# A change to a kernel

A Trainium2 kernel in Tile. Each change is traced through the code before it is run; then its result is given, and at the end why.

## The inputs

From the reference program:

~~~python
D_MODEL = 1024
BATCH = 1
SEQ = 512
DEPTH = 2
DEC_BATCH = 1
DEC_SEQ = 256
PAST_LEN = 128
GRID_W = 64
CHUNK = 128
A_WIDTH = D_MODEL // 2
A_GROUPS = 4
A_GROUP_DIM = A_WIDTH // A_GROUPS
NA_HEADS = 8
NA_HEAD_DIM = (D_MODEL - A_WIDTH) // NA_HEADS
NA_WIDTH = NA_HEADS * NA_HEAD_DIM
NA_KH_MAX = 8
NA_KW = 16
DIFF_HEADS = 8
DIFF_HEAD_DIM = D_MODEL // DIFF_HEADS // 2
DIFF_WIDTH = DIFF_HEADS * 2 * DIFF_HEAD_DIM
D_FF = 4 * D_MODEL
Q_BLOCK = 128
LN_EPS = 1e-5
DEEPNORM_ALPHA = (2 * DEPTH) ** 0.25
DEEPNORM_BETA = (8 * DEPTH) ** -0.25
kernel_name = "hybrid_gmlp_natten_diffattn_encoder"
_first_inputs = setup_inputs
_narrow_inputs = setup_inputs
~~~

The reference program's inputs, by name, type and shape:

~~~text
x_prompt: float32 [1, 512, 1024]
x_sample: float32 [1, 256, 1024]
l0_w_in: float32 [1024, 2560]
l0_w_out: float32 [1024, 1024]
l0_gate_ln_g: float32 [512]
l0_gate_ln_b: float32 [512]
l0_w_spatial: float32 [4, 128, 128]
l0_b_spatial: float32 [4, 128]
l0_na_rpb: float32 [8, 15, 31]
l0_ln1_g: float32 [1024]
l0_ln1_b: float32 [1024]
l0_w_ff1: float32 [1024, 4096]
l0_w_ff2: float32 [4096, 1024]
l0_ln2_g: float32 [1024]
l0_ln2_b: float32 [1024]
l1_w_in: float32 [1024, 3072]
l1_w_out: float32 [1024, 1024]
l1_lambda_q1: float32 [64]
l1_lambda_k1: float32 [64]
l1_lambda_q2: float32 [64]
l1_lambda_k2: float32 [64]
l1_subln_g: float32 [128]
l1_ln1_g: float32 [1024]
l1_ln1_b: float32 [1024]
l1_w_ff1: float32 [1024, 4096]
l1_w_ff2: float32 [4096, 1024]
l1_ln2_g: float32 [1024]
l1_ln2_b: float32 [1024]
~~~

## The kernel

This version passes the check below. Parts that the changes do not touch are left out, as marked.

~~~python
import math
from contextlib import ExitStack
import numpy as np
import concourse.bass as bass
import concourse.tile as tile
from concourse import mybir
from concourse.masks import make_identity
F32 = mybir.dt.float32
F32R = mybir.dt.float32r
AF = mybir.ActivationFunctionType
ALU = mybir.AluOpType
P = 128
D = 1024
NK = 8
NP, NS = 512, 256
NT = NP + NS
TT = NT // P
SPANS = [(0, 384), (384, 768)]
THIRDS = [(0, 256), (256, 512), (512, 768)]
NHEAD = 8
DH = 64
GRID_W = 64
KW = 16
RPB_R, RPB_C = 15, 31
BLK = (16, 32)
ROWS = (8, 4)
ROWLEN = (64, 128)
PAD = (17, 48)
RPB_ROWS = (15, 7)
DFF = 4096
EPS = 1e-5
ALPHA = 4.0 ** 0.25
LAM_INIT = 0.8 - 0.6 * math.exp(-0.3)
BIG = 1e30
HALVES = ((slice(0, DH), slice(DH, P)), (slice(DH, P), slice(0, DH)))
def flat(*lists):
    return [q for l in lists for q in l]
def weave(main, fill, held=0, free=0, lead=1.0, pre=0, ready=lambda fn: True):
    total_m, total_f = sum(c for c, _ in main), sum(c for c, _ in fill)
    done, i = 0.0, 0
    used = 0.0
    while used < pre and i < len(fill):
        used += fill[i][0]
        fill[i][1]()
        i += 1
    for n, (c, fn) in enumerate(main):
        fn()
        done += c
        while i < (len(fill) if n + 1 >= held else min(free, len(fill))) and used * total_m < done * total_f * lead and ready(fill[i][1]):
            used += fill[i][0]
            fill[i][1]()
            i += 1
    for _, fn in fill[i:]:
        fn()
def run(jobs):
    for _, fn in jobs:
        fn()
class Trunk:
    def __init__(self, ctx, tc, a, outs):
        self.ctx, self.tc, self.nc, self.a, self.outs = ctx, tc, tc.nc, a, outs
        nc = self.nc
        keep = ctx.enter_context(tc.tile_pool(name="keep", bufs=1))
        self.keep = keep
        self.psum = ctx.enter_context(
            tc.tile_pool(name="psum", bufs=1, space=bass.MemoryType.PSUM))
        self.small = ctx.enter_context(tc.tile_pool(name="small", bufs=1))
        self.wpool = ctx.enter_context(tc.tile_pool(name="wpool", bufs=1))
        self.xH = keep.tile([P, NK, NT], F32R, name="xh")
        self.xL = keep.tile([P, NK, NT], F32R, name="xl")
        self.nat = [keep.tile([P, D], F32, name=f"nat{t}") for t in range(TT)]
        self.ones = keep.tile([P, P], F32, name="ones")
        nc.vector.memset(self.ones, 1.0 / P)
        self.ident = keep.tile([P, P], F32, name="ident")
        make_identity(nc, self.ident)
        self.eps = keep.tile([P, 1], F32, name="eps")
        nc.vector.memset(self.eps, EPS)
        self.inv = keep.tile([P, 1], F32, name="inv")
        nc.vector.memset(self.inv, -1.0 / D)
        self.half = keep.tile([P, 1], F32, name="half")
# ... lines 80 to 84 left out
        self.hpool = ctx.enter_context(tc.tile_pool(name="hscr", bufs=1, space=bass.MemoryType.DRAM))
        self.edge = ctx.enter_context(tc.tile_pool(name="edge", bufs=1, side="right"))
        self.edge.tile([P, 8], F32, name="edge")
    def uid(self, s):
        self.n += 1
        return f"{s}{self.ph}_{self.n}"
    def bank(self, tag="ps"):
        return self.psum.tile([P, 512], F32, tag=tag, name=self.uid(tag), bufs={"ps": 3, "pa": 5}[tag])
    def warm(self, n):
        ps = self.bank("pa")[:, :P]
        for _ in range(n):
            self.nc.tensor.matmul(ps, self.ones, self.ones, start=True, stop=True)
    def stat(self, w=1):
        return self.small.tile([P, w], F32, tag=f"st{w}", name=self.uid("st"), bufs=20)
    def tok(self, t):
        return slice(t * P, (t + 1) * P)
    def mm3(self, ps, lh, ll, rh, rl, start, stop, more=False):
        kw = dict(skip_group_check=True) if more else {}
        mm = self.nc.tensor.matmul
        mm(ps, lh, rh, start=start, stop=False, **kw)
        mm(ps, lh, rl, start=False, stop=False, **kw)
        mm(ps, ll, rh, start=False, stop=stop, **kw)
    def split(self, src, hi, lo):
        self.nc.scalar.copy(hi, src)
        self.nc.vector.tensor_sub(lo, src, hi.bitcast(F32))
    def weights(self, src, pool=None, spare=False, parts=1, between=None):
        nc = self.nc
        raw = self.wpool.tile([P, D], F32, tag="raw", name=self.uid("raw"), bufs=3)
        if pool is None:
            hi, lo = [self.wpool.tile([P, D], F32R, tag="w", name=self.uid(n), bufs=8) for n in ("wh", "wl")]
        else:
            hi, lo = [pool.tile([P, D], F32R, tag="w2", name=self.uid(n)) for n in ("wh", "wl")]
        for i in range(parts):
            cs = slice(i * D // parts, (i + 1) * D // parts)
            nc.sync.dma_start(raw[:, cs], src[:, cs])
            nc.scalar.copy(hi[:, cs], raw[:, cs])
            (nc.gpsimd if spare else nc.vector).tensor_tensor(lo[:, cs], raw[:, cs], hi[:, cs].bitcast(F32), op=ALU.subtract)
            if between and i == 0:
                between()
        return hi, lo
    def proj_span(self, ws, a, b, evac, step=1):
        box = {}
        def q(k0):
            def f():
                if k0 == 0:
                    box["ps"] = self.bank()[:, :b - a]
                for k in range(k0, k0 + step):
                    wh, wl = [w[:, k * P:(k + 1) * P] for w in ws()]
                    self.mm3(box["ps"], wh, wl, self.xH[:, k, a:b], self.xL[:, k, a:b], k == 0, k == NK - 1)
                if k0 + step == NK:
                    evac(box["ps"], a, b)
            return f
        return [(1.28 * (b - a) * step, q(k)) for k in range(0, NK, step)]
    def row(self, t, vec, n=D):
        self.nc.sync.dma_start(t, bass.AP(tensor=vec.tensor, offset=vec.offset, ap=[[0, P], [1, n]]))
    def col(self, vec, name):
        t = self.keep.tile([P, 1], F32, name=name)
        self.nc.sync.dma_start(t, bass.AP(tensor=vec.tensor, offset=vec.offset, ap=[[1, P], [1, 1]]))
        return t
    def power(self, var, scale=1.0):
        ve, rs = self.stat(), self.stat()
        self.nc.vector.tensor_scalar(ve, var, scale, EPS, op0=ALU.mult, op1=ALU.add)
        self.pow = self.nc.gpsimd.tensor_tensor(rs, ve, self.half, op=ALU.pow)
        return rs
    def gate_norm(self, ps, xs, junk, g, b):
        nc = self.nc
        means, rs = [], []
        for p, x in zip(ps, xs):
            sm = self.stat()
            means.append(self.stat())
            nc.scalar.activation(x, p, AF.Gelu_apprx_tanh, accum_out=sm)
            nc.vector.tensor_scalar(means[-1], sm, -1.0 / 512, None, op0=ALU.mult)
        for x, mean, p in zip(xs, means, ps[:4] + [junk(), junk()]):
            sq = self.stat()
            nc.scalar.activation(p, x, AF.Square, bias=mean, scale=1.0, accum_out=sq)
            rs.append(self.power(sq, 1.0 / 512))
        for x, mean, r in zip(xs, means, rs):
            nc.vector.scalar_tensor_tensor(x, x, mean, g, op0=ALU.add, op1=ALU.mult)
            nc.vector.scalar_tensor_tensor(x, x, r, b, op0=ALU.mult, op1=ALU.add)
            yield
    def norm(self, x, sums, junk, g, b):
        nc = self.nc
        mean, sq = self.stat(), self.stat()
        nc.vector.scalar_tensor_tensor(mean, sums[0], sums[1], self.inv, op0=ALU.add, op1=ALU.mult)
        nc.scalar.activation(junk, x, AF.Square, bias=mean, scale=1.0, accum_out=sq)
        rs = self.power(sq, 1.0 / D)
        nc.vector.scalar_tensor_tensor(x, x, mean, g, op0=ALU.add, op1=ALU.mult)
        nc.vector.scalar_tensor_tensor(x, x, rs, b, op0=ALU.mult, op1=ALU.add)
    def last_norm(self, x, sums, part, g, b, junk, dst):
        nc = self.nc
        first, sq1 = part
# ... lines 176 to 187 left out
        for h in (one, two):
            nc.vector.scalar_tensor_tensor(x[:, h], x[:, h], rs, b[:, h], op0=ALU.mult, op1=ALU.add)
            nc.sync.dma_start(dst[:, h], x[:, h])
    def first_half(self, x, total, junk):
        mean, sq = self.stat(), self.stat()
        self.nc.vector.tensor_scalar(mean, total, -2.0 / D, None, op0=ALU.mult)
        self.nc.scalar.activation(junk[:, :512], x[:, :512], AF.Square, bias=mean, scale=1.0, accum_out=sq)
        return mean, sq
    def turn(self, t):
        nc = self.nc
        cs = self.tok(t)
        def q(i):
            def f():
                ps = self.bank("pa")
                for j in range(4):
                    k = 4 * i + j
                    nc.tensor.transpose(ps[:, j * P:(j + 1) * P], self.nat[t][:, k * P:(k + 1) * P], self.ident)
                self.split(ps.rearrange("p (k c) -> p k c", c=P),
                           self.xH[:, 4 * i:4 * i + 4, cs], self.xL[:, 4 * i:4 * i + 4, cs])
            return f
        return [(440, q(i)) for i in range(2)]
    def nat_group(self, ws, act, t, nh, first, total=None):
        nc = self.nc
        cs = slice(nh * 512, nh * 512 + 512)
        ps = self.bank()
# ... lines 213 to 221 left out
        else:
            nc.vector.scalar_tensor_tensor(x, ps, 1.0, x, op0=ALU.mult, op1=ALU.add, accum_out=total)
    def nat_quanta(self, ws, n, act, first):
        return [(656 * n, lambda t=t, nh=nh: self.nat_group(ws, act, t, nh, first))
                for t in range(TT) for nh in range(2)]
    def nat_last(self, ws, act, gb, junk, lag=2, out=False):
        nc = self.nc
        g, b = gb
# ... lines 230 to 252 left out
    def load_gb(self, pool, tag, g, b):
        out = []
        for v in (g, b):
            out.append(pool.tile([P, D], F32, tag=tag, name=self.uid("gb")))
            self.row(out[-1], v)
        return out
    def after_norm(self, jobs):
        left = TT - len(self.turns)
        for i, (a, b) in enumerate(THIRDS):
            while left < 2 * i + 2:
                run(self.turns.pop(0))
                left += 1
            for ws, spans in jobs:
                run(spans(a, b))
                if self.turns:
                    run(self.turns.pop(0))
                    left += 1
    def lazy(self, fn):
        box = []
        def get():
            if not box:
                box.append(fn())
            return box[0]
        return get
    def softmax_part(self, ps, bneg, pool, width):
        nc = self.nc
        p = pool.tile([P, self.pw], F32, tag="p", name=self.uid("p"))[:, :width]
        mn, sm, r = self.stat(), self.stat(), self.stat()
        nc.vector.tensor_tensor_reduce(out=p, in0=ps, in1=bneg, scale=1.0, scalar=3e38,
                                       op0=ALU.add, op1=ALU.min, accum_out=mn)
        nc.scalar.activation(p, p, AF.Exp, bias=mn, scale=-1.0, accum_out=sm)
        nc.vector.reciprocal(r, sm)
        return p, r, sm
    def keys(self, t):
        if t >= 4:
            return 0, 2, 4
        return (self.first[t], self.count[t], 0) if self.near else (0, 4, 0)
    def attention(self, pl, prob, values, emit):
# ... lines 291 to 294 left out
        def s(t):
            def f():
                p[t] = prob(t)
            return f
        def tr(t):
            def f():
                if "pt" not in box:
                    box["pt"] = [pl.tile([P, offs[-1]], F32R, tag="pt", name=self.uid("pt")) for _ in range(2)]
                    box["st"] = [pl.tile([P, 2, NS], F32R, tag="sp", name=self.uid("sp")) for _ in range(2)]
# ... lines 304 to 341 left out
        S = [(self.cost_s * (self.cost_r if t >= 4 else self.keys(t)[1] / 4) + (self.cost_x if t == 2 else 0), s(t))
             for t in range(TT)]
        T = [(self.cost_t * self.keys(t)[1], tr(t)) for t in range(TT)]
        V = [(1800 if self.near else 2600, pv(True)), (660 if self.near else 990, pv(False))]
        return S, T, V
    @staticmethod
    def runs(steps):
        out, i = [], 0
        while i < len(steps):
            j = i + 1
            while j < len(steps) and (j == i + 1 or steps[j] - steps[j - 1] == steps[i + 1] - steps[i]):
                j += 1
            out.append((i, j))
            i = j
        return out
    def qk_job(self, pool, src, scale, out, spare=False, stack=False):
        nc = self.nc
        ws = self.lazy(lambda: self.weights(src, spare=spare))
        def evac(ps, a, b):
            if "t" not in out:
                out["t"] = pool().tile([P, 2, NT], F32R, tag="h", name=self.uid("qk"))
            hi, lo = out["t"][:, 0, a:b], out["t"][:, 1, a:b]
            if stack:
                assert scale is not None or self.scored >= (3 if a == 0 else 5)
                for n, (own, other) in enumerate(HALVES):
                    hi = out["t"][own, n, a:b]
                    nc.scalar.activation(hi, ps[own], AF.Copy, scale=scale or 1.0)
                    if scale is None:
                        nc.scalar.copy(out["t"][other, n, a:b], ps[own])
                    else:
                        nc.vector.scalar_tensor_tensor(out["t"][other, n, a:b], ps[own], scale, hi.bitcast(F32),
                                                       op0=ALU.mult, op1=ALU.subtract)
                if scale is None:
                    for n, (own, _) in enumerate(HALVES):
                        nc.vector.tensor_sub(self.kl[own, n, a:b], ps[own], out["t"][own, n, a:b].bitcast(F32))
            elif scale is None:
                self.split(ps, hi, lo)
            else:
                nc.scalar.activation(hi, ps, AF.Copy, scale=scale)
                nc.vector.scalar_tensor_tensor(lo, ps, scale, hi.bitcast(F32), op0=ALU.mult, op1=ALU.subtract)
        def quanta(a, b):
            qs = self.proj_span(ws, a, b, evac)
            if stack and scale is None:
                qs[-1][1].after = 3 if a == 0 else 5
            return qs
        return ws, quanta
    def key_lows(self, pool):
        self.scored = TT
        self.kl = pool.tile([P, 2, NT], F32R, tag="kl", name=self.uid("kl"))
        for n, (_, other) in enumerate(HALVES):
            self.nc.gpsimd.memset(self.kl[other, n, :].bitcast(F32), 0.0)
    def v_job(self, pool, src, out, stack=False):
        ws = self.lazy(lambda: [self.weights(src[i]) for i in range(2)])
        def q(t, k0):
            def f():
                cs = self.tok(t)
                if "v" not in out:
                    if stack:
                        v = out["v"] = pool().tile([P, TT, 4, 2 * DH], F32R, tag="v", name=self.uid("v"))
                        out["parts"] = [v[:, :, :, s] for s in (slice(0, DH), slice(DH, 2 * DH))]
                    else:
                        out["v"] = [pool().tile([P, TT, 256], F32R, tag="v", name=self.uid("v")) for _ in range(2)]
# ... lines 404 to 409 left out
                if k0 == 4:
                    if stack:
                        self.split(out["ps"].rearrange("p (h d) -> p h d", d=DH), *[v[:, t] for v in out["parts"]])
                    else:
                        self.split(out["ps"], out["v"][0][:, t, :], out["v"][1][:, t, :])
            return f
        return ws, [(1320, q(t, k0)) for t in range(TT) for k0 in (0, 4)]
    def o_job(self, src, tiles, first):
        ws = self.lazy(lambda: [self.weights(s) for s in src])
        return ws, self.nat_quanta(ws, len(src), self.act_h(tiles), first)
    def act_h(self, tiles):
        return lambda j, t: (tiles()[j][:, 0, self.tok(t)], tiles()[j][:, 1, self.tok(t)])
    def fillers(self, per_unit):
        jobs = [(u, j) for u, js in enumerate(per_unit) for j in js]
        out = [[] for _ in per_unit]
        for i, (u, (ws, quanta)) in enumerate(jobs):
            if i == 0:
                out[u].append((0, ws))
            if i + 1 < len(jobs):
                out[u].append((0, jobs[i + 1][1][0]))
            out[u] += flat(*[quanta(a, b) for a, b in SPANS]) if callable(quanta) else quanta
        return out
    def pipeline(self, mains, fills, wait, lag=2):
        carry = []
        for u, (S, T, V) in enumerate(mains):
            main = S[:lag] + carry
            held = len(main)
            for t in range(lag, TT):
                main += [S[t], T[t - lag]]
            carry = T[TT - lag:] + V
            if u == len(mains) - 1:
                main += [(wait, fn) for _, fn in T[TT - lag:]]
                carry = V
            weave(main, fills[u], held, 12, 1.08 if self.near else 1.04, (1500 if self.near else 3600) if u else 0,
                  lambda fn: self.scored >= getattr(fn, "after", 0))
        run(carry)
    def side(self, name, side, bufs):
        guard = self.tc.tile_pool(name=name, bufs=1, side=side, reuse_waits="tile")
        m = guard.__enter__()
        class Side:
            tags = set(bufs)
            def tile(s, shape, dt, tag, name):
                return m.tile(shape, dt, tag=tag, name=name, bufs=bufs[tag])
            def end(s):
                guard.__exit__(None, None, None)
        return Side()
    @staticmethod
    def both(left, right):
        class Both:
            def tile(s, shape, dt, tag, name):
                return (right if tag in right.tags else left).tile(shape, dt, tag, name)
        return Both()
    def mix0(self, ahead):
        nc, a = self.nc, self.a
        left = self.side("m0l", "left", dict(h=9))
        right = self.side("m0r", "right", dict(v=1, p=4, pt=2, sp=2, tb=1, b=1, mk=1, kl=1))
        pl = self.both(left, right)
        qs, ks, vs = [{} for _ in range(4)], [{} for _ in range(4)], [{} for _ in range(2)]
        aT, bT = [], []
        def qjob(p):
            return self.qk_job(lambda: pl, a["wf0"][4 + p], -0.125, qs[p], stack=True)
        def kjob(p):
            return self.qk_job(lambda: pl, a["wf0"][8 + p], None, ks[p], stack=True)
        def vjob(g):
            return self.v_job(lambda: pl, a["wva0"][g], vs[g], True)
        def ojob(i, n, tiles, first):
            return self.o_job([a["wo0"][i + j] for j in range(n)], tiles, first)
        us = {}
        def ujob(g):
            ws = self.lazy(lambda: self.weights(a["wf0"][g]))
            def evac(ps, c, d):
                u = us[g, c] = pl.tile([P, 512], F32, tag="p", name=self.uid("u"))[:, :d - c]
                self.gelu = nc.scalar.activation(u, ps, AF.Gelu_apprx_tanh)
            return ws, flat(self.proj_span(ws, 0, NP, evac), self.proj_span(ws, NP, NT, evac))
        def mixed(g, sample):
            base, n, nb, w = (NP, 2, 2, 64) if sample else (0, 4, 4, 32)
            if not sample:
                aT.append(pl.tile([P, 2, NT], F32R, tag="h", name=self.uid("aT")))
            at = aT[g]
            cs = slice(base, base + n * P)
            mp = self.bank("pa")[:, :n * P]
            gs = slice((4 * sample + g) * P, (4 * sample + g + 1) * P)
            for j in range(n):
                i = 4 * sample + j
                nc.tensor.matmul(mp[:, j * P:(j + 1) * P], vc[i // 3][:, i % 3, g * P:(g + 1) * P],
                                 wsb[:, gs], start=True, stop=True)
            mx = pl.tile([P, 512], F32, tag="p", name=self.uid("mx"))[:, :n * P]
            bb = bsb[:, gs].rearrange("p (b s) -> p b s", s=w)[:, :, None, :].to_broadcast([P, nb, n, w])
            nc.vector.tensor_add(mx.rearrange("p (b t s) -> p b t s", t=n, s=w),
                                 mp.rearrange("p (t b s) -> p b t s", b=nb, s=w), bb)
            nc.vector.tensor_mul(mx, mx, us[g, base])
            self.split(mx, at[:, 0, cs], at[:, 1, cs])
        per = [[qjob(0), kjob(0)], [ujob(0)], [ujob(1)], [ujob(2)], [ujob(3)]]
        oA = ojob(2, 2, lambda: aT[2:4], False)
        per += [[vjob(0)], [qjob(1), kjob(1)], [ojob(0, 2, lambda: aT[:2], True)], [qjob(2), kjob(2)],
                [vjob(1)], [qjob(3), kjob(3)], [(oA[0], oA[1][:6])], [(oA[0], oA[1][6:])]]
        last = self.lazy(lambda: [self.weights(a["wo0"][4 + j], spare=True) for j in range(4)])
        fills = self.fillers(per)
        self.ph = "V"
        self.near, self.first, self.count, self.pw = True, (0, 0, 1, 2), (2, 3, 3, 2), 512
        self.warm(8)
        vps = [self.bank("pa" if t < 4 else "ps") for t in range(TT)]
        for k in range(NK):
            if k == 3:
                scratch, stores = self.na_rows(pl)
            if k == 6:
                for dst, src in stores:
                    nc.sync.dma_start(dst, src)
            xr = pl.tile([P, NT], F32, tag="h", name=self.uid("xr"))
            def ask():
                for c, d in SPANS if k == 0 else [(0, NT)]:
                    nc.sync.dma_start(xr[:, c:d], a["xt"][k][:, c:d])
                if k == 0:
                    c, d = SPANS[0]
                    self.split(xr[:, c:d], self.xH[:, 0, c:d], self.xL[:, 0, c:d])
# ... lines 525 to 530 left out
            wh, wl = [w[:, (k % 2) * 512:(k % 2) * 512 + 512] for w in ws]
            for t in range(TT):
                cs = self.tok(t)
                self.mm3(vps[t], self.xH[:, k, cs], self.xL[:, k, cs], wh, wl, k == 0, k == NK - 1)
# ... lines 535 to 539 left out
        gates = pl.tile([P, 3, 512], F32, tag="h", name="gates")
        gg, gb = gates[:, 0, :], gates[:, 1, :]
        self.row(gg, a["gate_g"], 512)
        self.row(gb, a["gate_b"], 512)
        wsb, bsb = [pl.tile([P, 1024], F32, tag="pt", name=n) for n in ("wsb", "bsb")]
        nc.sync.dma_start(wsb, a["wsp"])
        self.row(bsb, a["bsp"], 1024)
        for ws, _ in per[3]:
            ws()
        self.na_copies(scratch, 1)
        vg, vc = [[pl.tile([P, 3, 512], F32, tag="h", name=f"{n}{h}") for h in range(2)] for n in ("vg", "vc")]
        gated = self.gate_norm(vps, [vg[i // 3][:, i % 3, :] for i in range(TT)],
                               lambda: pl.tile([P, 512], F32, tag="p", name=self.uid("junk")), gg, gb)
        for i, _ in enumerate(gated):
            base, n, w = (0, 4, 32) if i < 4 else (4, 2, 64)
            j = i - base
            for t in range(base, base + n):
                nc.sync.dma_start(vc[t // 3][j * w:(j + 1) * w, t % 3, :],
                                  vg[i // 3][(t - base) * w:(t - base + 1) * w, i % 3, :])
        for ws, _ in per[4]:
# ... lines 560 to 563 left out
        with self.tc.high_priority(200):
            run(fills[0])
        for g in range(4):
            run(fills[1 + g])
            if g == 3:
                for t in range(TT):
                    nc.sync.dma_start(self.nat[t], a["x"][self.tok(t), :])
            mixed(g, 0)
# ... lines 572 to 575 left out
        with self.tc.issue_after(load.ins):
            self.constants(pl)
        fills[-1].insert(len(fills[-1]) * 2 // 3, (0, last))
        mains = []
        self.pw = 384
        for h in range(8):
            mains.append(self.na_unit(pl, h, qs, ks, vs, bT, tables))
        self.pipeline(mains, fills[5:], 1170)
        right.end()
        ahead()
        self.ph = "O0"
        gb = self.load_gb(pl, "h", a["ln10_g"], a["ln10_b"])
        self.nat_last(last, self.act_h(lambda: bT), gb,
                      lambda: pl.tile([P, D], F32, tag="h", name=self.uid("junk")), 3)
        left.end()
    def na_unit(self, pl, h, qs, ks, vs, bT, tables):
        nc = self.nc
        pr, n = divmod(h, 2)
        rows = slice(n * DH, n * DH + DH)
        box, raws = {}, self.raws
        self.cost_s, self.cost_r, self.cost_x, self.cost_t = 560, 0.62, 600, 122
        def prob(t):
            if t == 0:
                self.ph = f"N{h}"
                box["bn"] = self.na_table(pl, tables, raws[h])
            if t == 3 and h + 1 < NHEAD:
                raws.append(self.na_load(pl, tables, h + 1))
            self.scored = t
            k0, c, base = self.keys(t)
            cs, keys = self.tok(t), slice((base + k0) * P, (base + k0 + c) * P)
            q, k = qs[pr]["t"], ks[pr]["t"]
            s = self.bank("pa")[:, :c * P]
            nc.tensor.matmul(s, q[:, n, cs], k[:, n, keys], start=True, stop=False)
            nc.tensor.matmul(s, q[:, n, cs], self.kl[:, n, keys], start=False, stop=True)
            p, r, _ = self.softmax_part(s, box["bn"][t], pl, c * P)
            nc.scalar.activation(p, p, AF.Copy, scale=r)
            return p
        def values():
            return vs[pr // 2]["v"][:, :, h % 4]
        def emit(o, cs):
            if len(bT) == pr:
                bT.append(pl.tile([P, 2, NT], F32R, tag="h", name=self.uid("bT")))
            x = pl.tile([P, 512], F32, tag="p", name=self.uid("x"))[rows, :cs.stop - cs.start]
            nc.scalar.copy(x, o[HALVES[n][1]])
            nc.vector.tensor_add(x, o[rows], x)
            self.split(x, bT[pr][rows, 0, cs], bT[pr][rows, 1, cs])
        return self.attention(pl, prob, values, emit)
    def na_rows(self, pl):
        nc, a = self.nc, self.a
        dp = self.ctx.enter_context(self.tc.tile_pool(name="scr", bufs=1, space=bass.MemoryType.DRAM))
        scratch, stores = [], []
        for s in range(2):
            w, rows, rl = BLK[s], ROWS[s], ROWLEN[s]
            n = RPB_ROWS[s] * rl
            sm = pl.tile([P, n], F32, tag=("b", "h")[s], name=self.uid("rpb"))[:NHEAD, :]
# ... lines 631 to 635 left out
            base = dp.tile([NHEAD, n], F32, name=f"rpbp{s}")
            stores.append((base, sm))
            step = rows * rl + w
            scratch.append((base, dp.tile([NHEAD, P * step + w], F32, name=f"rpbs{s}"), step))
        return scratch, stores
    def na_masks(self, pl):
        nc, a = self.nc, self.a
        mk = pl.tile([P, 256], F32, tag="mk", name="mk")
        tmp = pl.tile([P, 512], F32, tag="p", name="mtmp")
        cols = self.keep.tile([P, 6], F32, name="cols")
        masks, at = {}, 0
        for s in range(2):
            w, rows, rl = BLK[s], ROWS[s], ROWLEN[s]
            cl, lo, hi = [cols[:, 3 * s + i:3 * s + i + 1] for i in range(3)]
            nc.sync.dma_start(cl, bass.AP(tensor=a["col"].tensor, offset=a["col"].offset + s * P, ap=[[1, P], [1, 1]]))
            nc.vector.tensor_scalar(lo, cl, float(w - 8), None, op0=ALU.add)
            nc.vector.tensor_scalar(hi, cl, float(w + 8), None, op0=ALU.add)
            X = tmp[:, s * 256:s * 256 + 3 * w]
            nc.gpsimd.iota(X, pattern=[[1, 3 * w]], base=0, channel_multiplier=0, allow_small_or_imprecise_dtypes=True)
            edge = tmp[:, s * 256 + 128:s * 256 + 130]
            nc.vector.tensor_scalar(edge[:, 0:1], hi, float(w + 16), None, op0=ALU.max)
            nc.vector.tensor_scalar(edge[:, 1:2], lo, float(16 if s == 0 else 48), None, op0=ALU.min)
            nb = 4 if s == 0 else 2
            kinds = [("first", 0, w, 2 * w, lo, edge[:, 0:1])]
            if s == 0:
                kinds.append(("mid", 1, 0, 3 * w, lo, hi))
            kinds.append(("last", nb - 1, 0, 2 * w, edge[:, 1:2], hi))
            for kind, t, x0, n, l, h in kinds:
                m, v = mk[:, at:at + n], tmp[:, s * 256 + 136:s * 256 + 136 + n]
                at += n
                nc.vector.tensor_scalar(m, X[:, x0:x0 + n], l, BIG, op0=ALU.is_lt, op1=ALU.mult)
                nc.vector.tensor_scalar(v, X[:, x0:x0 + n], h, BIG, op0=ALU.is_ge, op1=ALU.mult)
                nc.vector.tensor_add(m, m, v)
                masks[4 * s + t] = (m, x0, n)
        masks[2] = masks[1]
        return masks
    def na_copies(self, scratch, s):
        w, rows, rl = BLK[s], ROWS[s], ROWLEN[s]
        base, sc, step = scratch[s]
        for r in range(rows):
            self.nc.sync.dma_start(
                bass.AP(tensor=sc.tensor, offset=sc.offset + r * w * step,
                        ap=[[P * step + w, NHEAD], [step + 1, w], [1, rows * rl]]),
                bass.AP(tensor=base.tensor, offset=base.offset + (rows - 1 - r) * rl,
                        ap=[[RPB_ROWS[s] * rl, NHEAD], [0, w], [1, rows * rl]]))
    def na_load(self, pl, tables, h):
        raw = pl.tile([P, 768], F32, tag="tb", name=self.uid("tb"))
        for s in range(2):
            w, rows, rl = BLK[s], ROWS[s], ROWLEN[s]
            _, sc, step = tables[1][s]
            first = h * (P * step + w) + PAD[s] - 1 - (0 if s == 0 else 16)
            self.nc.sync.dma_start(
                raw[:, 384 * s:384 * s + 384].rearrange("p (i x) -> p i x", x=3 * w),
                bass.AP(tensor=sc.tensor, offset=sc.offset + first, ap=[[step, P], [rl, rows], [1, 3 * w]]))
        return raw
    def na_table(self, pl, tables, raw):
        nc = self.nc
        masks = tables[0]
        bn = pl.tile([P, 1408], F32, tag="b", name=self.uid("bn"))
        out, at = [None] * TT, 0
        for s in range(2):
            w, rows = BLK[s], ROWS[s]
            rv = raw[:, 384 * s:384 * s + 384].rearrange("p (i x) -> p i x", x=3 * w)
            for t in ((0, 1, 3) if s == 0 else (4, 5)):
# ... lines 700 to 710 left out
    SEQ = ("P1", "P5", "P6", "P3", "P7", "P2", "P4")
    BANK = {"P1": "a", "P6": "a", "P7": "a", "P4": "a", "P5": "d", "P3": "d", "P2": "b"}
    def fturn(self, t, box):
        nc = self.nc
        cs, c1 = self.tok(t), self.tok(t % 3)
# ... lines 716 to 718 left out
        def move(src, dh, dl):
            ps = self.bank("pa")
            for j in range(4):
                self.nc.tensor.transpose(ps[:, j * P:(j + 1) * P], src[:, j * P:(j + 1) * P], self.ident)
            self.split(ps.rearrange("p (k c) -> p k c", c=P), dh, dl)
        def main(i, src):
            ks = slice(4 * i, 4 * i + 4)
            move(src, self.xH[:, ks, cs], self.xL[:, ks, cs])
        def extra(i, src):
            xh, xl = box["x"]
            move(src, xh[:, i, :, c1], xl[:, i, :, c1])
        def t1():
            d = box[t] = self.wpool.tile([P, D], F32, tag="raw", name=self.uid("td"), bufs=3)
            nc.vector.tensor_sub(d[:, lo], x[:, lo], y[:, lo])
            main(0, d[:, lo])
        def t3():
            d = box[t][:, hi]
            nc.vector.tensor_sub(d, x[:, hi], x[:, lo])
            extra(1, d)
        def t2():
            d = box[t]
            nc.vector.tensor_sub(d[:, lo], x[:, hi], d[:, lo])
            extra(0, d[:, lo])
        def t4():
            d = box[t]
            nc.vector.tensor_sub(d[:, lo], y[:, hi], d[:, lo])
            extra(2, d[:, lo])
# ... lines 746 to 750 left out
    def operand(self, src, pool=None):
        if pool is None:
            w = self.wpool.tile([P, 2, 512], F32R, tag="w", name=self.uid("wh"), bufs=8)
        else:
            w = pool.tile([P, 2, 512], F32R, tag="w2", name=self.uid("wh"))
        self.split(src, w[:, 0, :], w[:, 1, :])
        return w[:, 0, :], w[:, 1, :]
    def ffn(self, layer, ahead=None):
# ... lines 759 to 761 left out
        NPAIR, EARLY, SUPER = 16, 3, [tuple(range(8)), tuple(range(8, 14))]
# ... lines 763 to 767 left out
        for p in range(EARLY):
            raw = self.wpool.tile([P, D], F32, tag="raw", name=self.uid("raw"), bufs=3)
# ... lines 770 to 774 left out
        tile = lambda tag, shape, dt=F32, pool=left: pool.tile(shape, dt, tag=tag, name=self.uid(tag))
        raws, F, hs, right = {}, {}, {}, []
        xh, xl = [tile(n, [P, 3, 4, 384], F32R) for n in ("xh", "xl")]
        box["x"] = xh, xl
        def load(p):
            if p < NPAIR:
                if p > 1:
                    raws[p] = tile("rw", [P, 8, 512])
                nc.sync.dma_start(raws[p][:, 2:6, :].rearrange("p (j h) c -> p j (h c)", j=2),
                                  w1[2 * p:2 * p + 2].rearrange("j p c -> p j c"))
# ... lines 785 to 790 left out
        hd = [self.hpool.tile([len(g), 7, P, 384], F32, name=f"hd{layer}{i}") for i, g in enumerate(SUPER + [(14, 15)])]
        one, two = slice(0, 384), slice(384, 768)
        X = {"P1": (0, one), "P2": (4, one), "P3": (4, two), "P5": (0, two), "P6": 0, "P7": 1, "P4": 2}
# ... lines 794 to 803 left out
        HAVE = {("P1",): 2, ("P5", "P6"): slice(0, 7, 6), ("P3", "P7"): slice(1, 8, 6), ("P2", "P4"): slice(3, 6, 2), ("P4",): 5}
        used, at = [0], [0]
        def summed(p):
            r = raws[p]
            nc.vector.tensor_tensor(r[:, 0], r[:, 4], r[:, 5], op=add)
            nc.vector.tensor_tensor(r[:, 6:8], r[:, 0:4:2], r[:, 2:6:2], op=sub)
            nc.vector.tensor_tensor(r[:, 1], r[:, 3], r[:, 6], op=sub)
        def prepare(upto=len(groups)):
            while at[0] < upto:
# ... lines 813 to 822 left out
                else:
                    h, l = [self.wpool.tile([P, 2, 512], F32R, tag="w", name=self.uid(n), bufs=8) for n in ("wh", "wl")]
# ... lines 825 to 852 left out
        def squared(p, x, src, dst):
            nc.scalar.activation(x, src, AF.Relu)
            nc.scalar.activation(dst, x, AF.Square)
        def first(p):
            f = F[p]
            if p not in hs:
                hs[p] = tile("hs", [P, 8, 384], pool=right[0])
            squared(p, f["t1"], f["t1"], hs[p][:, 0 if p >= 14 else 4])
            if "s1" in f:
                third(p)
        def third(p):
            h = hs[p]
            if p < 14:
                nc.vector.tensor_tensor(h[:, 2:4], h[:, 1:5:3], h[:, 4:8:3], op=sub)
# ... lines 867 to 897 left out
        def store(p):
            s = 0 if p < 8 else 1 if p < 14 else 2
            n = 7 if p < 14 else 4
            nc.sync.dma_start(hd[s][p - (0, 8, 14)[s], :n].rearrange("o p c -> p o c"), hs[p][:, :n])
        turns = self.turns
        self.turns = []
        T = {t: [fn for _, fn in q] for t, q in zip((3, 4, 5), turns)}
# ... lines 905 to 940 left out
    def quarter(self, t, w2, p, i, j):
        first = w2[2 * p + i]
        self.nc.sync.dma_start(t, bass.AP(tensor=first.tensor, offset=first.offset + 512 * j,
                                          ap=[[D, P], [2 * P * D, 2], [1, 512]]))
        return t
    def heads(self, layer, w2):
        self.ph = f"G{layer}0"
        return [self.quarter(self.wpool.tile([P, 2, 512], F32, tag="raw", name=self.uid("raw"), bufs=3), w2, 2 * c, 0, 0)
                for c in range(3)]
    def second(self, layer, left, right, SUPER, hd, w2, ahead, store, heads):
# ... lines 951 to 954 left out
        tile = lambda tag, shape, dt=F32, pool=left: pool.tile(shape, dt, tag=tag, name=self.uid(tag))
        W = [P, 2, 512]
        X = {(0, c): t for c, t in enumerate(heads)}
        Y, Z, V = {}, {}, {}
        SLOT = {"P1": 4, "P5": 1, "P6": 2, "P3": 6, "P7": 3, "P2": 5, "P4": 0}
# ... lines 960 to 962 left out
        def weight(s, n, c):
            p = SUPER[s][2 * c]
            if n == "P1" and (s, c) not in X:
                X[s, c] = self.quarter(tile("gx", W), w2, p, 0, 0)
            elif n == "P5":
                Y[s, c] = self.quarter(tile("gy", W), w2, p, 0, 1)
            elif n == "P6":
                Z[s, c] = self.quarter(tile("gz", W, pool=right), w2, p, 1, 1)
            elif n == "P2":
                V[s, c] = self.quarter(tile("gz", W, pool=right), w2, p, 1, 0)
        def hidden(s, n, c):
            hin[s, n, c] = tile("hi", [P, 2, 384])
            nc.sync.dma_start(hin[s, n, c], hd[s][2 * c:2 * c + 2, SLOT[n]].rearrange("j p c -> p j c"))
        def fetch(i):
            if i < len(units):
                weight(*units[i])
                hidden(*units[i])
        def halves(x):
            q = tile("hq", [P, 2, 768], F32R)
            self.split(x.rearrange("p j c -> p (j c)"), q[:, 0], q[:, 1])
            return q
        def prepare(i):
# ... lines 985 to 1002 left out
            w = [self.wpool.tile(W, F32R, tag="w", name=self.uid(v), bufs=8) for v in ("wh", "wl")]
# ... lines 1004 to 1027 left out
        def heavy(j, pool, tag):
            raw = self.wpool.tile([P, D], F32, tag="raw", name=self.uid("raw"), bufs=3)
            nc.sync.dma_start(raw, w2[28 + j])
            hi, lo = [tile(tag, [P, D], F32R, pool=pool) for _ in range(2)]
            self.split(raw, hi, lo)
            return hi, lo
# ... lines 1034 to 1039 left out
        right = self.side(f"g{layer}r", "right", dict(gz=4, gb=3))
        self.quarter(X[0, 3], w2, SUPER[0][6], 0, 0)
        self.quarter(Y[0, 0], w2, SUPER[0][0], 0, 1)
        LEAD, AHEAD = 3, 6
# ... lines 1044 to 1065 left out
        def act(j, t):
            return [hq[j][:, i, self.tok(t)] for i in range(2)]
        if ahead:
            ahead()
        gb = self.load_gb(right, "gb", a[f"ln2{layer}_g"], a[f"ln2{layer}_b"])
        self.turning = self.turn
        self.nat_last(lambda: ws, act, gb, lambda: right.tile([P, D], F32, tag="gb", name=self.uid("junk")), 2, ahead is None)
# ... lines 1073 to 1075 left out
    def mix1(self, ahead):
# ... lines 1077 to 1080 left out
        def unit(h):
# ... lines 1082 to 1105 left out
            def values():
                return [v[:, :, (h % 2) * P:(h % 2) * P + P] for v in vs[h // 2]["v"]]
            def emit(o, cs):
                if len(aT) == h:
                    aT.append(pl.tile([P, 2, NT], F32R, tag="h", name=self.uid("aT")))
                out = aT[h]
                w = cs.stop - cs.start
                sq = pl.tile([P, 512], F32, tag="p", name=self.uid("sq"))[:, :w]
                nc.scalar.activation(sq, o, AF.Square)
                def rms():
                    ms = self.bank("pa")[:, :w]
                    nc.tensor.matmul(ms, ones, sq, start=True, stop=True)
                    nc.scalar.activation(sq, ms, AF.Ln, bias=self.eps, scale=1.0)
                    nc.scalar.activation(sq, sq, AF.Exp, scale=-0.5)
                    nc.vector.tensor_mul(sq, o, sq)
                    nc.scalar.activation(out[:, 0, cs], sq, AF.Copy, scale=gcol)
                    nc.vector.scalar_tensor_tensor(out[:, 1, cs], sq, gcol, out[:, 0, cs].bitcast(F32),
                                                   op0=ALU.mult, op1=ALU.subtract)
                pend.append(rms)
            return self.attention(pl, prob, values, emit)
        def qjob(h):
            return self.qk_job(lambda: pl, a["wf1"][h], -0.125, qs[h], False, True)
        def kjob(h):
            return self.qk_job(lambda: pl, a["wf1"][8 + h], None, ks[h], False, True)
        def vjob(g):
            return self.v_job(lambda: pl, a["wva1"][g], vs[g])
        def ojob(g):
            return self.o_job([a["wo1"][2 * g + j] for j in range(2)], lambda: aT[2 * g:2 * g + 2], g == 0)
        lead = [qjob(0), kjob(0), qjob(1)]
        per = []
        for h in range(8):
# ... lines 1137 to 1145 left out
            per.append(js)
        fills = self.fillers(per)
        last = self.lazy(lambda: [self.weights(a["wo1"][4 + j]) for j in range(4)])
        fills[-1].insert(len(fills[-1]) * 2 // 3, (0, last))
        self.ph = "D"
        for ws, _ in lead:
            ws()
        yield
        left = self.side("m1l", "left", dict(h=8))
        right = self.side("m1r", "right", dict(v=2, p=7, pt=2, sp=2, tb=1, kl=1))
        pl = self.both(left, right)
        lam, ones, gcol = self.lam, self.ones, self.gcol
        self.near, self.pw = False, 512
        self.key_lows(pl)
        al = pl.tile([P, 1280], F32, tag="tb", name="al")
        parts = [(al[:, :896], 0, [[16, 7], [64, 8], [1, 16]], -48), (al[:, 896:], 1, [[32, 3], [64, 4], [1, 32]], -32)]
        for part, s, pattern, base in parts:
            pos = self.stat()
            nc.sync.dma_start(pos, bass.AP(tensor=a["pos"].tensor, offset=a["pos"].offset + s * P, ap=[[1, P], [1, 1]]))
            nc.vector.tensor_scalar(pos, pos, -1.0, None, op0=ALU.mult)
            nc.gpsimd.iota(part, pattern=pattern, base=base, channel_multiplier=0, allow_small_or_imprecise_dtypes=True)
            nc.scalar.activation(part, part, AF.Abs, bias=pos, scale=1.0)
        self.after_norm(lead)
        self.pipeline([unit(h) for h in range(8)], fills, 2535, 3)
        while pend:
            pend.pop(0)()
        right.end()
        ahead()
        self.ph = "O1"
        gb = self.load_gb(pl, "h", a["ln11_g"], a["ln11_b"])
        self.nat_last(last, self.act_h(lambda: aT[4:]), gb,
                      lambda: pl.tile([P, D], F32, tag="h", name=self.uid("junk")), 3)
        left.end()
        yield
    def constants(self, pl):
        nc, a = self.nc, self.a
        es = []
        for i in (1, 2):
            x, y = [pl.tile([P, 512], F32, tag="p", name=self.uid("lv"))[:, :DH] for _ in range(2)]
            self.row(x, a[f"lq{i}"], DH)
            self.row(y, a[f"lk{i}"], DH)
            nc.vector.tensor_mul(x, x, y)
            s, e = self.stat(), self.stat()
            nc.vector.reduce_sum(s, x, axis=mybir.AxisListType.X)
            nc.scalar.activation(e, s, AF.Exp)
            es.append(e)
        self.lam = self.keep.tile([P, 1], F32, name="lam")
# ... lines 1193 to 1196 left out
def trunk(tc, a, outs):
    with ExitStack() as ctx:
        t = Trunk(ctx, tc, a, outs)
        with tc.manual_schedule(engines={mybir.EngineType.PE, mybir.EngineType.SP}):
            f1 = t.ffn(1)
            m1 = t.mix1(lambda: next(f1))
            f0 = t.ffn(0, lambda: next(m1))
            t.mix0(lambda: next(f0))
            next(f0)
            next(m1)
            next(f1)
def blocks(x, s):
    return np.ascontiguousarray(np.swapaxes(x.reshape(-1, GRID_W // BLK[s], BLK[s], *x.shape[1:]), 0, 1)).reshape(x.shape)
def unblock(x, s):
    return np.swapaxes(x.reshape(GRID_W // BLK[s], -1, BLK[s], *x.shape[1:]), 0, 1).reshape(x.shape)
def host_layout(i):
    c = np.ascontiguousarray
    def ftiles(w):
        k, n = w.shape
        return c(w.reshape(NK, P, n // P, P).transpose(2, 1, 0, 3).reshape(n // P, P, NK * P))
    def vtiles(w):
        n = w.shape[1]
        return c(w.reshape(2, 4, P, n // 256, 256).transpose(3, 0, 2, 1, 4).reshape(n // 256, 2, P, 1024))
    def ktiles(w):
        return c(w.reshape(w.shape[0] // P, P, w.shape[1]))
    i = {k: np.asarray(v) for k, v in i.items()}
    x = np.concatenate([blocks(i[f"x_{n}"][0], s) for s, n in enumerate(("prompt", "sample"))], axis=0)
    ws, bs = [], []
    for s in range(2):
        o = blocks(np.arange(P), s)
        ws.append(i["l0_w_spatial"][:, o][:, :, o].transpose(2, 0, 1).reshape(P, 512))
        bs.append(i["l0_b_spatial"][:, o].reshape(512))
    pos = np.stack([blocks(np.arange(r * GRID_W), s)[:P] for s, r in enumerate(ROWS)]).astype(np.float32)
    w0, w1 = i["l0_w_in"], i["l1_w_in"]
    r = {
# ... lines 1232 to 1253 left out
def kernel(**inputs):
# ... lines 1255 to 1258 left out
    for name, v in host_layout(inputs).items():
        arrays[f"in_{name}_dram"] = v
        args[name] = nc.dram_tensor(f"in_{name}_dram", v.shape, mybir.dt.from_np(v.dtype), kind="ExternalInput").ap()
    outs = [nc.dram_tensor(f"out_{i}_dram", (n, D), F32, kind="ExternalOutput").ap() for i, n in enumerate((NP, NS))]
# ... lines 1263 to 1268 left out
~~~

## The check

Each version is built for the chip and then run in the instruction-level simulator with its race detector on. The run must end, and the outputs must be finite and agree with the reference within bounds. A version can fail by a data race, a semaphore race, a deadlock, NaN or inf, wrong values, a read of memory that it has not written, or a refusal by the build. The simulator fills memory that was never written with NaN and refuses most reads of bytes that still belong to an earlier tile. Tile gives a tile its slot at its first write; tiles of one tag take their slots in the order in which the code first writes them, while other ready work may be reordered; a deadlock over slots is found when the kernel is built.

## Change 1, to the kernel above

~~~diff
--- before.py
+++ after.py
@@ -462,7 +462,7 @@
     def mix0(self, ahead):
         nc, a = self.nc, self.a
         left = self.side("m0l", "left", dict(h=9))
-        right = self.side("m0r", "right", dict(v=1, p=4, pt=2, sp=2, tb=1, b=1, mk=1, kl=1))
+        right = self.side("m0r", "right", dict(v=1, p=4, x=1, pt=2, sp=2, tb=1, b=1, mk=1, kl=1))
         pl = self.both(left, right)
         qs, ks, vs = [{} for _ in range(4)], [{} for _ in range(4)], [{} for _ in range(2)]
         aT, bT = [], []
@@ -475,10 +475,12 @@
         def ojob(i, n, tiles, first):
             return self.o_job([a["wo0"][i + j] for j in range(n)], tiles, first)
         us = {}
+        def narrow():
+            return pl.tile([P, 384], F32, tag="p", name=self.uid("u"))
         def ujob(g):
             ws = self.lazy(lambda: self.weights(a["wf0"][g]))
             def evac(ps, c, d):
-                u = us[g, c] = pl.tile([P, 512], F32, tag="p", name=self.uid("u"))[:, :d - c]
+                u = us[g, c] = (narrow() if c else pl.tile([P, 512], F32, tag="sp", name=self.uid("u")))[:, :d - c]
                 self.gelu = nc.scalar.activation(u, ps, AF.Gelu_apprx_tanh)
             return ws, flat(self.proj_span(ws, 0, NP, evac), self.proj_span(ws, NP, NT, evac))
         def mixed(g, sample):
@@ -493,7 +495,7 @@
                 i = 4 * sample + j
                 nc.tensor.matmul(mp[:, j * P:(j + 1) * P], vc[i // 3][:, i % 3, g * P:(g + 1) * P],
                                  wsb[:, gs], start=True, stop=True)
-            mx = pl.tile([P, 512], F32, tag="p", name=self.uid("mx"))[:, :n * P]
+            mx = (narrow() if sample else pl.tile([P, 512], F32, tag="x", name=self.uid("mx")))[:, :n * P]
             bb = bsb[:, gs].rearrange("p (b s) -> p b s", s=w)[:, :, None, :].to_broadcast([P, nb, n, w])
             nc.vector.tensor_add(mx.rearrange("p (b t s) -> p b t s", t=n, s=w),
                                  mp.rearrange("p (t b s) -> p b t s", b=nb, s=w), bb)
@@ -506,7 +508,7 @@
         last = self.lazy(lambda: [self.weights(a["wo0"][4 + j], spare=True) for j in range(4)])
         fills = self.fillers(per)
         self.ph = "V"
-        self.near, self.first, self.count, self.pw = True, (0, 0, 1, 2), (2, 3, 3, 2), 512
+        self.near, self.first, self.count, self.pw = True, (0, 0, 1, 2), (2, 3, 3, 2), 384
         self.warm(8)
         vps = [self.bank("pa" if t < 4 else "ps") for t in range(TT)]
         for k in range(NK):
@@ -549,7 +551,7 @@
         self.na_copies(scratch, 1)
         vg, vc = [[pl.tile([P, 3, 512], F32, tag="h", name=f"{n}{h}") for h in range(2)] for n in ("vg", "vc")]
         gated = self.gate_norm(vps, [vg[i // 3][:, i % 3, :] for i in range(TT)],
-                               lambda: pl.tile([P, 512], F32, tag="p", name=self.uid("junk")), gg, gb)
+                               lambda: pl.tile([P, 512], F32, tag="sp", name=self.uid("junk")), gg, gb)
         for i, _ in enumerate(gated):
             base, n, w = (0, 4, 32) if i < 4 else (4, 2, 64)
             j = i - base
@@ -580,7 +582,7 @@
         self.pw = 384
         for h in range(8):
             mains.append(self.na_unit(pl, h, qs, ks, vs, bT, tables))
-        self.pipeline(mains, fills[5:], 1170)
+        self.pipeline(mains, fills[5:], 1170, 3)
         right.end()
         ahead()
         self.ph = "O0"
@@ -615,7 +617,7 @@
         def emit(o, cs):
             if len(bT) == pr:
                 bT.append(pl.tile([P, 2, NT], F32R, tag="h", name=self.uid("bT")))
-            x = pl.tile([P, 512], F32, tag="p", name=self.uid("x"))[rows, :cs.stop - cs.start]
+            x = pl.tile([P, 512], F32, tag="x", name=self.uid("x"))[rows, :cs.stop - cs.start]
             nc.scalar.copy(x, o[HALVES[n][1]])
             nc.vector.tensor_add(x, o[rows], x)
             self.split(x, bT[pr][rows, 0, cs], bT[pr][rows, 1, cs])
@@ -641,7 +643,7 @@
     def na_masks(self, pl):
         nc, a = self.nc, self.a
         mk = pl.tile([P, 256], F32, tag="mk", name="mk")
-        tmp = pl.tile([P, 512], F32, tag="p", name="mtmp")
+        tmp = pl.tile([P, 512], F32, tag="x", name="mtmp")
         cols = self.keep.tile([P, 6], F32, name="cols")
         masks, at = {}, 0
         for s in range(2):
@@ -1181,7 +1183,7 @@
         nc, a = self.nc, self.a
         es = []
         for i in (1, 2):
-            x, y = [pl.tile([P, 512], F32, tag="p", name=self.uid("lv"))[:, :DH] for _ in range(2)]
+            x, y = [pl.tile([P, 512], F32, tag="sp", name=self.uid("lv"))[:, :DH] for _ in range(2)]
             self.row(x, a[f"lq{i}"], DH)
             self.row(y, a[f"lk{i}"], DH)
             nc.vector.tensor_mul(x, x, y)
~~~

### Trace

1. The diff, hunk by hunk.
   - `right` gains `x=1`.
   - `narrow()` makes a [128, 384] F32 "p" tile. `u` moves to "sp" for the prompt and to narrow "p" for the sample.
   - `mx` moves to "x" for the prompt and to narrow "p" for the sample.
   - Initial `pw` goes from 512 to 384.
   - The gate junk tile moves from "p" to "sp".
   - The pipeline call gets `lag` 3 instead of 2.
   - In `emit`, `x` moves to "x".
   - `mtmp` moves to "x".
   - The `lv` tiles in `constants` move to "sp".

2. Space. Four "p" slots at 512 floats took 4 × 2048 = 8192 B. Four at 384 floats take 6144 B, and the new "x" adds 2048 B, so the sum is again 8192 B. The "sp" slot holds `[P, 2, NS]`, which is 2 × 256 × 4 = 2048 B, equal to [P, 512] F32. Nothing grows on the printed lines.

3. Does every narrow tile fit its use? The `u` sample span is 768 − 512 = 256 columns, and sample `mx` is 2 × 128 = 256. Softmax widths are `c * P` with c of 2, 3, 3, 2 for the prompt and 2 for the sample, at most 384. All are in bounds. "x" is in `right.tags`, so `both` routes it to the right pool.

4. Can the single "x" slot block? The prompt `mx` is read by the `split` that ends each `mixed(g, 0)`, and none of its readers waits on a later `mx`. `emit` finishes with its tile in the same way: copy, add, split. `mtmp` is read only by the mask operations. No cycle shows there. Two "sp" slots carry `u` for the prompt: `us[g, 0]` is used in `mixed(g, 0)` right after `run(fills[1 + g])`, so at most one or two are live. Two `lv` tiles per trip of `constants` also fit.

5. Lag 3 and the "p" slots. With u > 0 the main order is S0, S1, S2, T3', T4', T5', V', V', S3, T0, and so on (a prime marks the previous unit). Before T3', p3', p4' and p5' are live and S0 takes the fourth slot, so S1's softmax must wait for T3'. Does that alone close a cycle? PE only needs PSUM for S1 and S2. Three "pa" banks hold scores, and T3' can take a fourth of five. The transposes then free p3'. This is a stall, not a cycle, unless hidden attention lines hold more banks.

6. The other effect of lag is where the fills land, since PE is under `manual_schedule` and runs in code order. The critical resource is `v=1`. Heads 0 to 3 use `vs[0]` and heads 4 to 7 use `vs[1]`. `fills[5:][4]` is `fills[9]`, which is `[vjob(1)]`, woven into unit 4. Unit 4's main list carries unit 3's V jobs, which still read `vs[0]`. So the first write of `vs[1]`, the `split` in `v_job` at `k0 == 4`, must wait until both V' jobs are done.

7. Costs in unit 4.
   - S costs are 280, 420, 1020 (t == 2 adds 600), 280, 347.2 and 347.2, together 2694.4.
   - T costs are 244, 366, 366, 244, 244, 244, together 1708.
   - V costs are 1800 + 660 = 2460.
   - `total_m` = 6862.4 and `total_f` = 12 × 1320 = 15840. With lead 1.08 the fill target is 2.493 × done.
   - Fill item 0 is the next job's `ws` at cost 0. Items 1 and 2 are t=0, 3 and 4 are t=1, 5 and 6 are t=2, and 7 is the first half of t=3.

8. Old order as a baseline: held = 6. `pre` 1500 runs items 0 to 2, so used = 2640. After S0, S1, T4', T5', done = 1188 and the target is 2961, so item 3 runs (3960). After the first V', done = 2988 and the target is 7449, so items 4, 5 and 6 run (7920). Then the second V' comes. Exactly t = 0, 1, 2 are pending before it, which is three banks. The "ps" tag has 3, so the old order just fits.

9. New order: held = 8. `pre` again leaves used = 2640. After S2, done = 1720 and the target is 4288, so items 3 and 4 run (5280). After T3', 1964 gives 4896 and nothing runs. After T4', 2208 gives 5504, so item 5 runs (6600). After T5', 2452 gives 6113 and nothing runs. After the first V', done = 4252 and the target is 10600: item 6 (7920), item 7 (9240), item 8 (10560), item 9 (11880). The limit before the held point is `min(free, len(fill))` = 12, so it does not stop them. `ready` passes too, since v jobs have no `after`.

10. Does item 7 need a fourth bank? Banks for t = 0, 1, 2 are full and their evacuations write `vs[1]`. That tile has no slot until the second V' has read `vs[0]`. The second V' is behind item 7 on PE. Item 7 starts t=3 and must have a new accumulation bank. The line that takes it lies in the left-out part of `v_job`; `bank()` defaults to "ps" with 3 slots, the tag `proj_span` uses, and step 8's exact fit agrees with it. The loop then is: item 7 waits for a bank, the bank for the t=0 split, the split for the "v" slot, the slot for the second V', and that V' for item 7 in PE order.

11. Can something break the loop? ACT and DVE may be reordered, but the split needs the slot itself. PE order is fixed by the manual schedule. The Trainium skill's page on TensorE says matmuls start and complete in program order, so the chip would not pass item 7 either. `pv` is hidden, but a 660-cost second V' must multiply the remaining tokens by `values()`, which is `vs[0]`. If `pv` took a "ps" bank, pressure would only be higher.

12. Other places. The `kl` assertion still holds: `scored` reaches 3 and 5 before the marked quanta, and the `pre` quanta in units 1, 3 and 5 reach only early q work. The reused memory of step 4 is ordered by slots.

13. Weighing: widths, space and the new tags close. The lag change pushes a fourth v accumulation ahead of the last reader of the only "v" slot, a cycle over slots that the build would find. The remaining doubt is the hidden bank line in `v_job`. The forecast is a deadlock.

Verdict before the run: it deadlocks (chance of passing: 10 in 100).

### Result

The version deadlocked.

~~~text
DeadlockException: Deadlock detected!
Tile vN3_375_2059 (needed by I-2085, InstTensorCopy from kernel.py::108) is waiting for a slot of tag 'v' of pool 'm0r' (bufs=1); all of that tag's slots are held by vN0_147_1022.
Tile bnN5_432_2376 (needed by I-2377, InstTensorTensor from kernel.py::706) is waiting for a slot of tag 'b' of pool 'm0r' (bufs=1); all of that tag's slots are held by bnN4_377_2087.
Tile tbN5_465_2535 (needed by I-2536, InstDMACopy from kernel.py::689) is waiting for a slot of tag 'tb' of pool 'm0r' (bufs=1); all of that tag's slots are held by tbN4_404_2273.
Tile psN4_400_2209 (needed by I-2210, InstMatmult from kernel.py::104) is waiting for a slot of tag 'ps' of pool 'psum' (bufs=3); all of that tag's slots are held by psN3_376_2060, psN4_393_2126, psN4_396_2163.
Tile whN5_459_2502 (needed by I-2505, InstTensorCopy from kernel.py::120) is waiting for a slot of tag 'w' of pool 'wpool' (bufs=8); all of that tag's slots are held by whN3_341_1922, whN3_344_1928, whN3_373_2054, whN4_429_2358, wlN3_342_1923, wlN3_345_1929, wlN3_374_2055, wlN4_430_2359.
If the tiles on a line above must be live at the same time, raise bufs= for their tag or give some of them another tag.
  line 1265, in kernel: with tile.TileContext(nc) as tc:
~~~

## Trying a fix

Steps 9 and 10 found it: `vN3_375_2059` needs `vN0_147_1022`'s slot, and `psN4_400_2209` is item 7, behind the three held "ps" banks. With lag 3 kept, item 7 must follow both carried V jobs; an `after` of 3 places it behind S3.

~~~diff
--- before.py
+++ after.py
@@ -414,5 +414,8 @@
                         self.split(out["ps"], out["v"][0][:, t, :], out["v"][1][:, t, :])
             return f
-        return ws, [(1320, q(t, k0)) for t in range(TT) for k0 in (0, 4)]
+        jobs = [(1320, q(t, k0)) for t in range(TT) for k0 in (0, 4)]
+        if stack:
+            jobs[6][1].after = 3
+        return ws, jobs
     def o_job(self, src, tiles, first):
         ws = self.lazy(lambda: [self.weights(s) for s in src])
~~~

During the carried jobs `scored` is 2, so `ready` stops before the fourth accumulation. S3 follows the second V job, which frees the "v" slot and then the banks. The three earlier accumulations fit, and `pre` reaches only t=0. Unit 0 merely moves its fourth token behind S3; `mix1` is unaffected. No space is added. The remaining risk is a later fault in units 5 to 7, with four "p" slots under lag 3, hidden by this one. Chance of passing: 86 in 100.

The patched version passed the check.

The run confirms the cure for the build, and no fault in units 5 to 7 stopped the patched version, which was not run on a chip. Lag 3 and all the new tags stay. Given up is part of the fill between unit 3's two V jobs: item 6 stays there, and items 7 to 9 now follow S3. The patch adds a little order that is not needed: item 7 could follow the second V job directly, and unit 0 has no carried jobs.

## Why change 1 failed

The rule comes from the message and the code: a slot is freed only after its last reader, and PE is under `manual_schedule`. PE work that cannot start until a slot is freed, directly or through a chain of other slots, may therefore not stand on PE ahead of the work that must free it. Items 1 to 6 may stand ahead of the second V job, because they have their banks and only their splits wait for the "v" slot; item 7 may not, because its bank waits for those splits. Before the change no line enforced this: with lag 2 the fill budget happened to run out at item 6, before the second V job. The patched version enforces it through `ready`.

On a chip. The build stops while the instructions are being ordered, so no program exists and nothing reaches a chip.

On a chip. The build stops while the instructions are being ordered, so no program exists and nothing reaches a chip.

The trace in hindsight. The forecast was right. Steps 6, 9 and 10 decided it, and the message shows their loop. The costs and targets recount as written, and step 8's old order does stop at three banks.

Step 5 is false in "Three "pa" banks hold scores": S0's softmax has the fourth 'p' slot and frees its score, so two stay blocked, S1 and S2. That pressure was no cycle: the patched version keeps lag 3 with four 'p' slots and passed.

Step 10 rested on a left-out line of `v_job`, and step 11 on left-out lines of `attention`. The message settles the first: the accumulators are in 'ps'. It also shows all three banks held by them, so step 11's "If `pv` took a "ps" bank" was not needed. That the second V job reads `vs[0]` still rests on left-out lines of `attention`; the slot held by `vN0_147_1022` and the passing patch agree with it.

To carry over. When a change, such as a new pipeline lag, moves where work lands in a fixed PE order, replay that order up to the last reader of each tile whose slot a later tile must wait for, and count how many accumulators of the next tile open before that reader against the banks of their tag.
